# A change to a kernel

A Trainium2 kernel in raw Bass. Each change is traced through the code before it is run; then its result is given, and at the end why.

## The inputs

From the reference program:

~~~python
D_MODEL = 1024
BATCH = 1
SEQ = 256
DEPTH = 2
PLE_DIM = 256
N_EVEN = (DEPTH + 1) // 2
N_ODD = DEPTH // 2
DA_HEADS = 4
DA_HEAD_DIM = 64
DA_V_DIM = 2 * DA_HEAD_DIM
DA_QK_WIDTH = DA_HEADS * 2 * DA_HEAD_DIM
DA_WIDTH = DA_HEADS * DA_V_DIM
ROPE_THETA = 500000.0
ROT_DIM = DA_HEAD_DIM // 4
Q_BLOCK = 128
SC_WIDTH = 512
SC_WIDTH_CONV = 3
EVEN_IN_WIDTH = 3 * DA_QK_WIDTH // 2 * 2 // 2 * 0 + DA_QK_WIDTH * 2 + DA_WIDTH + 3 * SC_WIDTH
GM_WIDTH = D_MODEL
GM_GROUPS = 8
GM_GROUP_CH = GM_WIDTH // GM_GROUPS
GM_CHUNK = 128
D_FF = 2816
N_EXPERTS = 8
TOP_K = 2
MOE_BLOCK = 256
RMS_EPS = 1e-6
LN_EPS = 1e-5
HEAD_DIM = 64
D_MIX = D_MODEL
N_MIXERS = 4
N_GROUP_HEADS = D_MIX // (N_MIXERS * HEAD_DIM)
QB = 128
NEG = -1e30
TINY = 1e-30
BIG = 1e9
SWA_HEADS = N_GROUP_HEADS
SWA_KV_HEADS = 2
SWA_WINDOW = 128
MLA_HEADS = N_GROUP_HEADS
MLA_Q_RANK = 3 * D_MODEL // 16
MLA_KV_RANK = D_MODEL // 8
MLA_NOPE = 64
MLA_ROPE = 32
MLA_V = 64
ROPE_THETA_2 = 10000.0
NSA_CMP_LEN = 32
def setup_inputs(seed=0):
    out = dict(first_inputs(seed))
    for name, value in second_inputs(seed + 1).items():
        if name != "x":
            out[name + "_2"] = value
    return out
def setup_inputs(seed=0):
    import zlib
    import numpy as np
    out = dict(_drawn_inputs(seed))
    spreads = {}
    factors = {'ln_ple': 3.44,
     'c_ln_b': 4.944,
     'norm_mix_g_2': 8.0,
     'norm_mlp_g_2': 4.542,
     'b_ada_2': 2.674,
     'swa_sinks_2': 28.112,
     'mla_q_norm_g_2': 8.0,
     'mla_kv_norm_g_2': 8.0,
     'nsa_cmp_pos_k_2': 8.0,
     'nsa_cmp_pos_v_2': 31.15,
     'nsa_cmp_k_w1_2': 4.334,
     'nsa_cmp_k_w2_2': 4.198,
     'final_norm_g_2': 8.293}
    for name, (base, spread) in spreads.items():
        noise = np.random.default_rng([zlib.crc32(name.encode()), seed]).standard_normal(out[name].shape)
        drawn = base * np.exp(spread * noise) if base else spread * noise
        out[name] = jnp.asarray(drawn.astype(out[name].dtype))
    for name, factor in factors.items():
        out[name] = (out[name] * factor).astype(out[name].dtype)
    return out
~~~

## The kernel

This version passes the check below. Parts that the changes do not touch are left out, as marked.

~~~python
import math
from contextlib import ExitStack
import numpy as np
import concourse.bass as bass
from concourse import mybir
F32 = mybir.dt.float32
F32R = mybir.dt.float32r
I32 = mybir.dt.int32
U32 = mybir.dt.uint32
ALU = mybir.AluOpType
ACT = mybir.ActivationFunctionType
AX = mybir.AxisListType
P = 128
D = 1024
S = 256
KT = D // P
QB = S // P
BANK = 512
# ... lines 19 to 21 left out
PAIRS = 3
# ... lines 23 to 28 left out
NCMP = S // 16 - 1
RMS_EPS = 1e-6
# ... lines 31 to 45 left out
W_QK = 0
W_V = W_QK + 4
W_BCH = W_V + 2
W_OUT0 = W_BCH + 6
# ... lines 50 to 62 left out
def stream_order():
# ... lines 64 to 66 left out
    for n in range(SLOTS):
        if n in hosts:
            host, first, put = hosts[n], n, 0
        if host is not None:
# ... lines 71 to 88 left out
def buffers_of_halves():
    moe = range(2 * W_MOE, 2 * W_PLE1)
    buffer = [(m - moe.start) % MOE_PAIRS if m in moe else m % PAIRS for m in range(2 * SLOTS)]
    held, before = {}, []
# ... lines 93 to 97 left out
def reach(done):
    m = done
    while m < 2 * SLOTS and BEFORE[m] < done:
        m += 1
    return m
# ... lines 103 to 115 left out
COLS = {}
_at = 0
for _n, _w in [("gain", 80), ("subln", 1), ("conv", 12), ("invf", 1), ("bs", 8), ("router", 64),
# ... lines 119 to 123 left out
NCOLS = _at
FIRST_COLS = COLS["cmpw2"][0]
NORM_AT = {k: i for i, k in enumerate((0, 1, 2, 3, 5, 6, 7, 8, 9))}
GAINED_AT = {4: 0, 6: 4, 7: 8, 8: 12, 9: 16}
OWN_TILES, ACT_TILES = (0, 1, 4, 5), (2, 3, 6, 7)
SQUARES = (2, 3, 3, 3, 3, 2, 4, 3, 3, 3, 3)
# ... lines 130 to 136 stand in the diff
def mix_bank(block_layer, g):
    return 6 + g % 2 if block_layer is None else 6
def head_of(kind, u):
    return 2 * (u % 2) + u // 2 if kind in ("moba", "nsac", "nsas", "nsaw") else u
GROUP_BASE = [0, 4, 16]
# ... lines 142 to 145 left out
def build(nc, a, out):
    stream, consts, pos, lam_in, ln_rows, w_s, sinks, bada_rows, fin_row, x_in = (
        a[n] for n in ("stream", "consts", "pos", "lam", "ln_rows", "w_s", "sinks", "bada_rows", "fin_row", "x"))
    with ExitStack() as ctx:
# ... lines 150 to 153 left out
        ps = ctx.enter_context(nc.psum_tensor("ps", [P, 8, BANK], F32))
        ring = sb("ring", [P, RING, SLOT])
        w_hi = sb("w_hi", [P, PAIRS, HALF], F32R)
        w_lo = sb("w_lo", [P, PAIRS, HALF], F32R)
        x_hi = sb("x_hi", [P, KT, S], F32R)
        x_lo = sb("x_lo", [P, KT, S], F32R)
        h_hi = sb("h_hi", [P, 2, BANK], F32R)
        h_lo = sb("h_lo", [P, 2, BANK], F32R)
        resid = sb("resid", [P, QB, D])
        xT = sb("xT", [P, KT, S])
# ... lines 164 to 169 left out
        stat = sb("stat", [P, 16])
        neghalf = sb("neghalf", [P, 8])
        soft = sb("soft", [P, 4, 4, 4])
        csilu = sb("csilu", [P, KT])
# ... lines 174 to 178 left out
        sub8 = sb("sub8", [P, 1])
# ... lines 180 to 195 left out
        def col(name, a=0, n=None):
            lo, hi = COLS[name]
            return con[:, lo + a:(lo + a + n if n is not None else hi)]
        ident = col("ident")
        zqk = arena[:, 0:2048].rearrange("p (t s) -> p t s", s=S)
        zbch = arena[:, 2048:5120].rearrange("p (t s) -> p t s", s=S)
        v1 = arena[:, 5120:6144].rearrange("p (b n) -> p b n", b=QB)
        cos0, sin0 = arena[:, 6144:6400], arena[:, 6400:6656]
# ... lines 204 to 259 left out
        root_asked = sem("root_asked")
        root_ready = sem("root_ready")
# ... lines 262 to 277 left out
        roped = sem("roped")
# ... lines 279 to 289 left out
        catT_ready = sem("catT_ready")
        catT_hi = sem("catT_hi")
        catT_kept = sem("catT_kept")
# ... lines 293 to 369 left out
        def rep(ap, n):
            return ap.unsqueeze(1).broadcast_to([ap.shape[0], n, ap.shape[1]])
# ... lines 372 to 396 left out
        def _(pe):
# ... lines 398 to 405 left out
            def keep_warm(n, b):
                for _ in range(n):
                    pe.matmul(ps[:, b, :], x_hi[:, 6, 0:P], x_lo[:, 4:6, :].rearrange("p a s -> p (a s)"),
                              start=True, stop=True)
            def rowsT(k):
                def turn(t, f):
                    at = ps[:, 4 + f // 2, (f % 2) * S + t * P:(f % 2) * S + (t + 1) * P]
                    c = slice(f * P, (f + 1) * P)
                    return pe.transpose(at, (resid if k == 6 else rows)[:, t, c], ident)
# ... lines 415 to 419 left out
                for f in range(4):
                    turn(0, f)
                scaled(2)
                for f in range(KT):
                    if f == 4:
                        for late in range(4, KT):
                            turn(0, late)
                        scaled(3)
                    last = turn(1, f)
                    if f % 2:
                        last.then_inc(rowsT_ready, 1)
                if k != 4:
                    unsplit[0] = KT * NORM_AT[k]
            def x_tile(k):
                if unsplit[0] is not None:
                    pe.wait_ge(normed, unsplit[0] + k + 1)
                    if k == KT - 1:
                        unsplit[0] = None
            def feature_tile(m, b, i):
                w = half_slot(m, KT)
                for k in range(KT):
                    x_tile(k)
                    last = product(ps[:, b, i * S:(i + 1) * S], [v[:, k, :] for v in w],
                                   (x_hi[:, k, :], x_lo[:, k, :]), k == 0, k == KT - 1)
# ... lines 444 to 451 left out
            def row_tile(m, lhs, b0, start, stop):
                w = half_slot(m, 1)
                for t in range(QB):
                    row_part(w, t, lhs, b0, start, stop)
                    if t == 1:
                        row_end[0].then_inc(half_done, 1)
            def row_part(w, t, lhs, b0, start, stop):
                for h in range(2):
                    row_end[0] = product(ps[:, b0 + 2 * t + h, :], [v[:, t * P:(t + 1) * P] for v in lhs],
                                            [v[:, 0, h * BANK:(h + 1) * BANK] for v in w], start, stop)
            def last_rows(m, lhs, b0, start):
                w = []
                for t in range(QB):
                    for n in range(len(lhs)):
                        if t == 0:
                            w.append(half_slot(m + n, 1))
                        row_part(w[n], t, lhs[n], b0, start and n == 0, n == len(lhs) - 1)
                        if t == 1:
                            row_end[0].then_inc(half_done, 1)
                    if t == 0:
                        row_end[0].then_inc(first_rows, 1)
            def row_product(n0, b0, branch=False, at_four=None):
                whole = KT - 3 if branch else KT
                for k in range(whole):
                    if k == 4 and at_four is not None:
                        at_four()
                    x_tile(k)
                    row_tile(2 * n0 + k, (x_hi[:, k, :], x_lo[:, k, :]), b0, k == 0, k == KT - 1)
                if branch:
                    last_rows(2 * n0 + whole, [(x_hi[:, k, :], x_lo[:, k, :]) for k in range(whole, KT)], b0, False)
            def value_rows(n0, b0=4, between=None):
                for k in range(KT):
                    if k == 4 and between is not None:
                        between()
                    if k % 2 == 0:
                        w = half_slot(2 * n0 + k // 2, 2)
                    for t in range(QB):
                        last = product(ps[:, b0 + t, :], [v[:, k, t * P:(t + 1) * P] for v in (x_hi, x_lo)],
                                       [v[:, k % 2, :] for v in w], k == 0, k == KT - 1)
                    if k % 2:
                        last.then_inc(half_done, 1)
            def cat_transpose(tiles_):
                for t in range(QB):
                    for half in range(tiles_ // 4):
# ... lines 496 to 499 left out
                        last.then_inc(catT_ready, 1)
            def attention_parts(layer):
                groups = attention_groups(layer)
                base = GROUP_BASE[0 if layer is None else layer + 1]
                def scores(i):
                    kind, qb, hg = groups[i]
                    g = base + i
                    b = score_bank(layer, g, i)
                    if i >= 1 and (layer is None or i <= TAIL):
                        pe.wait_ge(max_ready, g)
                    elif i >= 2:
                        pe.wait_ge(max_ready, g - 1)
                    kw = NCMP if kind == "nsac" else P * (qb + 1)
                    qs = slice(qb * P, (qb + 1) * P)
                    for u in range(4):
                        if kind == "diff":
                            r, h = 64 * (u // 2), 2 * hg + u % 2
                            q, k = zqk[r:r + 64, h, qs], zqk[r:r + 64, 4 + h, 0:kw]
                        elif kind == "swa":
                            r = 64 * (u // 2)
                            q, k = zT[r:r + 64, T_SWAQ + u % 2, qs], zT[r:r + 64, T_SWAK, 0:kw]
                        elif kind == "moba":
                            r = 64 * (u // 2)
                            q, k = zT[r:r + 64, T_MOBQ + u % 2, qs], zT[r:r + 64, T_MOBK + u % 2, 0:kw]
                        elif kind == "mla":
# ... lines 525 to 533 left out
                def transposes(i):
                    kind, qb, hg = groups[i]
# ... lines 536 to 538 left out
                    nkb = 1 if kind == "nsac" else qb + 1
# ... lines 540 to 546 left out
                def mix(i):
                    kind, qb, hg = groups[i]
# ... lines 549 to 598 left out
            def down(n, j, ready, first, final):
                pe.wait_ge(hid_ready, ready(j))
                lhs = [[v[:, j % 2, kk * S:(kk + 1) * S] for v in (h_hi, h_lo)] for kk in range(2)]
                if final:
                    last_rows(2 * n, lhs, 4, False)
                    return
                for kk in range(2):
                    row_tile(2 * n + kk, lhs[kk], 4, first and kk == 0, False)
# ... lines 607 to 617 left out
            def ada_columns(l, p0):
                for part in (p0, p0 + 1):
                    for f in range(KT):
                        c = KT * part + f
# ... lines 622 to 632 left out
            def rotations():
                pe.wait_ge(projT_kept, 4)
                pe.wait_ge(tables_in, 16)
                for t in range(8):
                    last = pe.matmul(ps[:, 4 + t // 2, (t % 2) * S:(t % 2 + 1) * S], col("rot0"), zqk[:, t, :],
# ... lines 638 to 640 left out
            value_rows(W_V, 0, rotations)
            def gate_tile(s, i):
                if i == 0 and s >= 2:
                    pe.wait_ge(projT_kept, 4 + s - 1)
                feature_tile(2 * (W_BCH + s) + i, 2 + s % 2, i)
            scores, transposes, mix = attention_parts(None)
            pe.wait_ge(roped, 1)
            pe.wait_ge(vrows_kept, 1)
# ... lines 649 to 664 stand in the diff
            swiglu(W_FFN0)
            def ple(layer, n0):
                row_product(n0, 0)
                pe.wait_ge(ple_split, layer + 1)
                last_rows(2 * (n0 + 4), [[v[:, 0, k * S:(k + 1) * S] for v in (h_hi, h_lo)] for k in range(2)], 4, True)
# ... lines 670 to 692 left out
            pe.wait_ge(catT_kept, 6)
# ... lines 694 to 696 left out
            for t in range(QB):
                for k in range(KT):
                    last = pe.matmul(ps[:, 0, t * 8:(t + 1) * 8], xT[:, k, t * P:(t + 1) * P],
                                     col("router", k * 8, 8), start=k == 0, stop=k == KT - 1)
# ... lines 701 to 717 left out
            def moe_up(m, k0, s, c0):
                w = half_slot(m, 2)
                for i in range(2):
                    k = k0 + i
                    last = product(ps[:, s % 2, :], [v[:, k, c0:c0 + P] for v in (x_hi, x_lo)],
                                   [v[:, i, :] for v in w], k == 0, k == KT - 1)
# ... lines 724 to 785 left out
            def expert(w, turn_, x):
# ... lines 787 to 800 left out
                def turn(j):
                    pe.wait_ge(w.hid_ready, e(J1, j + 1))
                    for i in range(2):
                        c = 256 * (j % 2) + i * P
                        last = pe.transpose(ps[:, 2, c:c + P], hid_rows[:, j % 2, i * P:(i + 1) * P], ident)
                    last.then_inc(w.hidT_ready, 1)
# ... lines 807 to 852 left out
            for l in range(2):
# ... lines 854 to 975 left out
                pe.wait_ge(catT_kept, 10 + 4 * l)
# ... lines 977 to 990 left out
        def _(dve):
            steps = [0]
            def link(ins):
                steps[0] += 1
                ins.then_inc(dve_step, 1)
                dve.wait_ge(dve_step, steps[0])
# ... lines 997 to 1015 left out
            def split_to(m_end):
                for m in range(split_at[0], min(m_end, split_end[0])):
                    if m % 2 == 0:
                        for slot in ada_before(m // 2):
                            fold(slot)
                    dve.wait_ge(hi_ready, m + 1)
                    a = m % 2 * HALF
                    hi, lo = half_buffer(m)
                    q = PLACE["work", m // 2]
                    dve.tensor_tensor(lo, ring[:, q % RING, a:a + HALF], hi.bitcast(F32), ALU.subtract)\
                        .then_inc(lo_ready, 1)
                    split_at[0] = m + 1
# ... lines 1028 to 1033 left out
            roots = [0]
            def root(src, n, scale, eps):
                dve.tensor_scalar(stat[:, 0:n], src, scale, eps, ALU.mult, ALU.add).then_inc(root_asked, 1)
                roots[0] += 1
                dve.wait_ge(root_ready, roots[0])
# ... lines 1039 to 1041 left out
            def ask_root(k, t):
# ... lines 1043 to 1048 left out
                elif t == 0:
                    if SQUARES[k] == 2:
                        link(dve.tensor_tensor_reduce(out=rows[:, 0, :], in0=resid[:, 0, :], in1=resid[:, 0, :],
                                                      scale=1.0, scalar=0.0, op0=ALU.mult, op1=ALU.add,
# ... lines 1053 to 1062 left out
                ins.then_inc(root_asked, 1)
# ... lines 1064 to 1066 left out
            def scale(k, t):
                dve.wait_ge(root_ready, asked[t])
# ... lines 1069 to 1084 left out
            def norm(k, gain, shift=None, next_half=None, before=None, between=None):
# ... lines 1086 to 1106 left out
                for f in range(KT):
                    for ahead_ in turns.get(f, ()):
                        modulate(ahead_)
                    dve.wait_ge(normed_hi, KT * NORM_AT[k] + (f + 1 if shift is not None else f // 2 * 2 + 2))
                    hi = x_hi[:, f, :].bitcast(F32)
# ... lines 1112 to 1121 left out
            def gain(k):
# ... lines 1123 to 1149 left out
            def attention_parts(layer):
                groups = attention_groups(layer)
                base = GROUP_BASE[0 if layer is None else layer + 1]
                def soften(i):
                    kind, qb, hg = groups[i]
# ... lines 1155 to 1159 left out
                    scale = 96.0 ** -0.5 if kind == "mla" else 0.125
# ... lines 1161 to 1165 left out
                    else:
                        table = {"swa": col("window", qb * S, kw), "nsac": col("nsac", qb * NCMP, NCMP)}
# ... lines 1168 to 1178 left out
                    if kind == "nsac":
                        dve.tensor_scalar(m, m, GUARD, -scale, ALU.max, ALU.mult).then_inc(max_ready, 1)
                    else:
                        dve.tensor_scalar(m, m, -scale, None, ALU.mult).then_inc(max_ready, 1)
                def finish(i):
                    kind, qb, hg = groups[i]
# ... lines 1185 to 1189 left out
                    w = P if kind == "diff" else 64
                    src = ps[:, mix_bank(layer, g), 0:4 * w].rearrange("p (u n) -> p u n", u=4)
                    if kind == "diff":
# ... lines 1193 to 1196 left out
                        link(dve.tensor_tensor(rows[:, qb, hg * S:(hg + 1) * S], xT[:, 0, :], xT[:, 1, :], ALU.add))
                        return
                    m0 = {"swa": 0, "mla": 256, "moba": 768}.get(kind, 512)
                    dst = rows[:, qb, m0:m0 + 256].rearrange("p (u n) -> p u n", u=4)
                    if kind.startswith("nsa"):
                        b = "csw".index(kind[3])
                        if (kind, qb) == ("nsas", 0):
                            dve.wait_ge(gates_ready, layer + 1)
                        link(dve.tensor_tensor(coef, rden, gates[:, qb, 4 * b:4 * b + 4], ALU.mult))
# ... lines 1206 to 1232 left out
            def hidden(j, ready, done, paired):
                split_to(2 * done + PAIRS)
# ... lines 1235 to 1237 left out
                if paired:
                    slots_done(done)
                    other = ps[:, 2 * p + 1, :]
                if hids[0]:
                    dve.wait_ge(hid_ready, hids[0])
                link(dve.tensor_tensor(ff[:, 2, :], acth[:, p, :], other, ALU.mult))
                split(h_hi[:, p, :], h_lo[:, p, :], ff[:, 2, :]).then_inc(hid_ready, 1)
                hids[0] += 1
            def keep_cat(count, before, gain=None):
                for n in range(count):
                    dve.wait_ge(catT_hi, before + n + 1)
                    t, h = (n, 0) if count == 2 else (n // 2, n % 2)
                    at = slice(None), slice(4 * h, 4 * h + 4), slice(t * P, (t + 1) * P)
                    src = ps[:, 4 + 2 * t + h, :].rearrange("p (f s) -> p f s", f=4)
                    hi = x_hi[at].bitcast(F32)
                    if gain is None:
                        ins = dve.tensor_tensor(x_lo[at], src, hi, ALU.subtract)
                    else:
                        ins = dve.scalar_tensor_tensor(out=x_lo[at], in0=src, scalar=gain, in1=hi,
                                                       op0=ALU.mult, op1=ALU.subtract)
                    ins.then_inc(catT_kept, 1)
# ... lines 1259 to 1263 left out
            def scale_columns(l, i):
                dve.wait_ge(ada_taken, 2 * l + i + 1)
                dve.scalar_tensor_tensor(out=modg[:, i, :], in0=ada[:, 16 * i + 8:16 * i + 16], scalar=1.0,
                                         in1=gain(6 + 2 * l + i), op0=ALU.add, op1=ALU.mult).then_inc(modg_ready, 1)
# ... lines 1268 to 1272 left out
            scale(0, 0)
            norm(0, gain(0), next_half=1)
            split_to(PAIRS + 1)
# ... lines 1276 to 1281 left out
            split_to(PAIRS + 2)
# ... lines 1283 to 1292 left out
            split_to(PAIRS + 4)
            for i in range(2):
                link(dve.tensor_tensor_reduce(out=rows[:, 0, 0:64], in0=lamv[:, 128 * i:128 * i + 64],
                                              in1=lamv[:, 128 * i + 64:128 * i + 128], scale=1.0, scalar=0.0,
                                              op0=ALU.mult, op1=ALU.add, accum_out=lam[:, i:i + 1]))
            dve.memset(lam[:, 4:8], 1.0).then_inc(lam_asked, 1)
            split_to(2 * W_V + PAIRS)
            dve.wait_ge(lam_exp, 1)
            link(dve.tensor_tensor(lam[:, 0:1], lam[:, 3:4], lam[:, 2:3], ALU.subtract))
            link(dve.tensor_scalar(lam[:, 0:1], lam[:, 0:1], -LAMBDA_INIT, None, ALU.add))
            for i in (6, 7):
                dve.tensor_copy(lam[:, i:i + 1], lam[:, 0:1])
            link(dve.tensor_scalar(sub8[:, :], col("subln"), 1.0 - LAMBDA_INIT, None, ALU.mult))
            dve.wait_ge(tables_in, 16)
            dve.wait_ge(rot_ready, 1)
# ... lines 1308 to 1329 stand in the diff
                                                       scalar=col("conv", 3 * i + tap, 1), in1=zh[:, i, lag:S],
                                                       op0=ALU.mult, op1=ALU.add)
                    link(ins)
            soften, finish = attention_parts(None)
            soften(0)
            for i in range(4):
                split_to(reach(2 * (W_BCH + i)))
                if i >= 1:
# ... lines 1338 to 1366 stand in the diff
            norm(1, gain(1), next_half=2 * (W_OUT0 + 4) + 2)
            for j in range(J1):
                hidden(j, lambda j: j + 1, W_FFN0 + swiglu_up(j) + 1, True)
            def split_ple(layer):
                split(h_hi[:, 0, :], h_lo[:, 0, :], col("ple", 2 * S * layer, 2 * S)).then_inc(ple_split, 1)
            add_branch(2, W_FFN0 + 3 * J1)
            norm(2, gain(2), next_half=2 * W_PLE0 + 1)
            split_ple(0)
            def ple(layer, k, last=None):
# ... lines 1376 to 1378 left out
                for t in range(QB):
# ... lines 1380 to 1383 left out
                    for half in range(2):
# ... lines 1385 to 1389 left out
                        if last is not None and half == 1:
# ... lines 1391 to 1394 left out
                scale(k, 0)
# ... lines 1396 to 1399 left out
            norm(3, gain(3), next_half=2 * W_CIN + 1, between=both_columns)
# ... lines 1401 to 1403 left out
            for t in range(QB):
# ... lines 1405 to 1409 left out
                link(dve.tensor_copy(stat[:, 8 + t:9 + t], mv[:, t, 1:2]))
            root(stat[:, 8:10], 2, 1.0, LN_EPS)
            dve.wait_ge(ln_in, 16 * 3)
            for t in range(QB):
                link(dve.tensor_scalar(v_rows[:, t, :], v_rows[:, t, :], mv[:, t, 0:1], stat[:, t:t + 1],
                                       ALU.subtract, ALU.mult))
# ... lines 1416 to 1427 left out
            keep_cat(4, 2)
            add_branch(4, W_COUT + 4, first_half=1)
            norm(4, gain(4))
# ... lines 1431 to 1477 left out
            def take(w, counts, c0=0):
                for h in range(2):
                    dve.wait_ge(w.gathered_hi, counts[h])
                    f = slice(4 * h, 4 * h + 4)
                    dve.tensor_tensor(x_lo[:, f, c0:c0 + P], ps[:, 6 + h, :].rearrange("p (f c) -> p f c", f=4), x_hi[:, f, c0:c0 + P].bitcast(F32),
                                      ALU.subtract).then_inc(w.gathered_lo, 1)
            def moe_lo(s):
                dve.wait_ge(moe.hidT_hi, s + 1)
                c = 256 * (s % 2)
                dve.tensor_tensor(h_lo[:, s % 2, 0:256], ps[:, 2, c:c + 256], h_hi[:, s % 2, 0:256].bitcast(F32),
                                  ALU.subtract).then_inc(moe.hidT_lo, 1)
# ... lines 1489 to 1525 left out
            def expert(w, turn, x, at):
                def e(per, plus):
                    return turn * (2 * per) + (x * per + plus)
                def ahead(halves):
                    for m in range(at[0], min(x * EH + halves + PAIRS, BODY)):
                        dve.wait_ge(w.hi_ready, turn * BODY + (2 * w.first + m + 1))
                        a = m % 2 * HALF
                        dve.tensor_tensor(w_lo[:, m % PAIRS, :], ring[:, m // 2 % RING, a:a + HALF],
                                          w_hi[:, m % PAIRS, :].bitcast(F32), ALU.subtract).then_inc(w.lo_ready, 1)
                        at[0] = m + 1
                def lo(j):
                    dve.wait_ge(w.hidT_hi, e(J1, j + 1))
                    c = 256 * (j % 2)
                    dve.tensor_tensor(h_lo[:, j % 2, 0:256], ps[:, 2, c:c + 256], h_hi[:, j % 2, 0:256].bitcast(F32),
                                      ALU.subtract).then_inc(w.hidT_lo, 1)
# ... lines 1541 to 1681 left out
        def _(act):
            steps = [0]
            def link(ins):
                steps[0] += 1
                ins.then_inc(act_step, 1)
                act.wait_ge(act_step, steps[0])
            split_at, split_end = [0], [2 * W_PLE1]
            def split_to(m_end):
                for m in range(split_at[0], min(m_end, split_end[0])):
                    q, a = PLACE["work", m // 2], m % 2 * HALF
                    act.wait_ge(landed[q % RING], 16 * (q // RING + 1))
                    if BEFORE[m] >= 0:
                        act.wait_ge(half_done, BEFORE[m] + 1)
                    act.activation(half_buffer(m)[0], ring[:, q % RING, a:a + HALF], ACT.Copy).then_inc(hi_ready, 1)
                    split_at[0] = m + 1
# ... lines 1697 to 1699 left out
            def square(src, junk, n):
                act.activation(junk, src, ACT.Square, accum_out=stat[:, n:n + 1]).then_inc(squared, 1)
# ... lines 1702 to 1723 left out
            def norm_hi(k, splits=None, between=None):
# ... lines 1725 to 1737 left out
                for f in range(KT):
                    if k < 6:
                        ins = act.activation(x_hi[:, f, :], tile_(f), ACT.Copy, scale=col("gain", 8 * k + f, 1))
                    else:
# ... lines 1742 to 1747 left out
                        ins = act.activation(x_hi[:, f, :], xT[:, f, :], ACT.Copy)
# ... lines 1749 to 1757 left out
            def keep_tiles(dst, count, n0, first=0):
                for s in range(first, count):
                    slots_done(n0 + s + 1)
                    act.activation(dst[:, 2 * s:2 * s + 2, :].rearrange("p a s -> p (a s)"),
                                   ps[:, s % 4, :], ACT.Copy).then_inc(projT_kept, 1)
            def keep_input(n0, s):
# ... lines 1764 to 1766 left out
                if t != T_KC:
                    ins = act.activation(zT[:, t:t + 2, :], src, ACT.Copy)
                else:
                    for half, to in ((0, 0), (0, 1), (1, 0), (1, 1)):
                        t = (T_KC, T_VC)[half]
                        ins = act.activation(zT[64 * to:64 * to + 64, t:t + 2, :],
                                             src[64 * half:64 * half + 64], ACT.Copy)
                ins.then_inc(projT_kept, 1)
            def attention_parts(layer):
                groups = attention_groups(layer)
                base = GROUP_BASE[0 if layer is None else layer + 1]
                def exps(i):
                    kind, qb, hg = groups[i]
                    g = base + i
                    kw = NCMP if kind == "nsac" else P * (qb + 1) + (kind == "swa")
                    act.wait_ge(max_ready, g + 1)
                    for u in range(4):
                        o = head_of(kind, u)
                        sc = score[:, g % 2, u, 0:kw]
                        ins = act.activation(sc, sc, ACT.Exp, bias=soft[:, g % 4, 0, u:u + 1],
                                             scale=96.0 ** -0.5 if kind == "mla" else 0.125,
                                             accum_out=soft[:, g % 4, 1, o:o + 1])
                    ins.then_inc(exp_ready, 1)
                def keep(i):
                    kind, qb, hg = groups[i]
                    g = base + i
                    nkb = 1 if kind == "nsac" else qb + 1
# ... lines 1794 to 1797 left out
                    act.activation(probT[0:kp, g % 2, 0:4 * nkb, :].rearrange("p a b -> p (a b)"),
                                   bank(4, 2)[0:kp, 0:4 * nkb * P], ACT.Copy).then_inc(probT_kept, 1)
                return exps, keep
            def attention_rest(parts, first, count):
                exps, keep = parts
                for i in range(first, count):
                    keep(i)
                    if i + 2 < count:
                        exps(i + 2)
            def keep_cat(count, before, gain=None):
                for n in range(count):
                    act.wait_ge(catT_ready, before + n + 1)
                    t, half = (n, 0) if count == 2 else (n // 2, n % 2)
                    act.activation(x_hi[:, 4 * half:4 * half + 4, t * P:(t + 1) * P],
                                   ps[:, 4 + 2 * t + half, :].rearrange("p (f s) -> p f s", f=4),
                                   ACT.Copy, scale=1.0 if gain is None else gain).then_inc(catT_hi, 1)
            def activations(j, done, func, paired):
                slots_done(done)
# ... lines 1816 to 1819 left out
            keep_tiles(zqk, 4, W_QK)
            act.wait_ge(angles_ready, 1)
            act.activation(sin0, ang, ACT.Sin).then_inc(sines_ready, 1)
            act.activation(cos0, turns, ACT.Sin).then_inc(sines_ready, 1)
            act.wait_ge(lam_asked, 1)
            act.activation(lam[:, 2:4], lam[:, 0:2], ACT.Exp).then_inc(lam_exp, 1)
            slots_done(W_V + 2)
            act.activation(v1.rearrange("p b n -> p (b n)"), bank(0, 2), ACT.Copy).then_inc(vrows_kept, 1)
            def keep_gate_tile(s):
                slots_done(W_BCH + s + 1)
                t = BCH_TILE[s]
                act.activation(zbch[:, t:t + 2, :].rearrange("p a s -> p (a s)"), ps[:, 2 + s % 2, :], ACT.Copy)\
                    .then_inc(projT_kept, 1)
            exps, keep = attention_parts(None)
            exps(0)
            for i in range(4):
                split_to(reach(2 * (W_BCH + i)))
                keep(i)
                split_to(reach(2 * (W_BCH + i) + 1))
                if i + 1 < 4:
# ... lines 1840 to 1847 stand in the diff
            norm_hi(1, 2 * (W_OUT0 + 4) + PAIRS)
            for j in range(J1):
                activations(j, W_FFN0 + swiglu_up(j) + 1, ACT.Silu, True)
            def ple(layer):
                slots_done((W_PLE0, W_PLE1)[layer] + 4)
                for b in range(4):
                    act.activation(rows[:, b // 2, (b % 2) * BANK:(b % 2 + 1) * BANK], ps[:, b, :], ACT.Sigmoid)\
                        .then_inc(ple_gated, 1)
            def keep_gates(l, banks):
                for n in range(4):
                    act.wait_ge(gates_summed, 4 * l + n + 1)
                    act.activation(grow[:, n // 2, n % 2 * BANK:(n % 2 + 1) * BANK], ps[:, banks[n], :], ACT.Copy)\
                        .then_inc(gates_kept, 1)
            split_to(2 * W_PLE0 + 1)
            norm_hi(2, 2 * W_PLE0 + PAIRS, lambda: keep_gates(0, (0, 1, 2, 3)))
            ple(0)
            split_to(2 * W_CIN + 1)
            norm_hi(3, 2 * W_CIN + PAIRS)
# ... lines 1866 to 1876 left out
            keep_cat(4, 2)
            split_to(2 * (W_COUT + 4) + 1)
            square_rows(4, 2 * (W_COUT + 4) + PAIRS)
# ... lines 1880 to 1882 left out
            def take(w, counts, c0=0):
                for h in range(2):
                    act.wait_ge(w.gather_ready, counts[h])
                    f = slice(4 * h, 4 * h + 4)
                    act.activation(x_hi[:, f, c0:c0 + P], ps[:, 6 + h, :].rearrange("p (f c) -> p f c", f=4), ACT.Copy)\
                        .then_inc(w.gathered_hi, 1)
            def moe_hi(s):
                act.wait_ge(moe.hidT_ready, s + 1)
                c = 256 * (s % 2)
                act.activation(h_hi[:, s % 2, 0:256], ps[:, 2, c:c + 256], ACT.Copy).then_inc(moe.hidT_hi, 1)
            def keep_y(e):
                slots_done(down_slot(e * J1 + J1 - 1) + 1)
                for h in range(2):
                    act.activation(y_hi[:, h * BANK:(h + 1) * BANK], ps[:, 4 + h, :], ACT.Copy).then_inc(moe.y_kept, 1)
            def moe_step(s):
# ... lines 1898 to 1901 left out
                if s >= 1:
                    split_to(reach(2 * (n + 1)))
# ... lines 1904 to 1906 left out
                if j == 5:
                    act.wait_ge(moe.selT_ready, e + 1)
                    act.activation(pickT, ps[:, 3, 0:256], ACT.Copy).then_inc(moe.selT_kept, 1)
# ... lines 1910 to 1917 left out
            def expert(w, turn, x, at):
                def e(per, plus):
                    return turn * (2 * per) + (x * per + plus)
                def ahead(halves):
                    for m in range(at[0], min(x * EH + halves + PAIRS, BODY)):
# ... lines 1923 to 1925 left out
                        if m >= PAIRS:
                            act.wait_ge(w.done, turn * BODY + (2 * w.first + m + 1 - PAIRS))
# ... lines 1928 to 1930 left out
                def done(halves):
                    ahead(halves)
                    act.wait_ge(w.done, turn * BODY + (2 * w.first + x * EH + halves))
                ahead(0)
                def hi(j):
                    act.wait_ge(w.hidT_ready, e(J1, j + 1))
                    c = 256 * (j % 2)
                    act.activation(h_hi[:, j % 2, 0:256], ps[:, 2, c:c + 256], ACT.Copy).then_inc(w.hidT_hi, 1)
# ... lines 1939 to 1968 left out
            for l in range(2):
# ... lines 1970 to 1979 left out
                act.activation(v2.rearrange("p b n -> p (b n)"), bank(4, 2), ACT.Copy).then_inc(vrows_kept, 1)
# ... lines 1981 to 1987 left out
                def keep_queries():
                    act.wait_ge(half_done, h0 + 2 * B_SMALL + 1)
                    act.activation(qm.rearrange("p h s -> p (h s)"), bank(2, 2), ACT.Copy).then_inc(mlaheads_kept, 1)
# ... lines 1991 to 1994 left out
                def keep_values():
                    act.wait_ge(half_done, h0 + 2 * B_SMALL + 2)
                    act.activation(vm.rearrange("p b n -> p (b n)"), bank(2), ACT.Copy).then_inc(mlaheads_kept, 1)
# ... lines 1998 to 2001 left out
                def keep_columns():
                    act.wait_ge(cmpT_ready, l + 1)
                    act.activation(hidc[:, :, 0:NCMP], ps[:, 7, 0:32].rearrange("p (v n) -> p v n", v=2)[:, :, 0:NCMP],
                                   ACT.Copy).then_inc(cmpact_ready, 1)
                def keep_blocks():
                    act.wait_ge(cmp_ready, l + 1)
                    link(act.activation(kcmp[:, 0:NCMP], ps[:, 7, 32:32 + NCMP], ACT.Copy))
                    act.activation(vcmp[0:NCMP, :], ps[0:NCMP, 7, 64:128], ACT.Copy).then_inc(cmp_kept, 1)
# ... lines 2010 to 2038 left out
        def _(pool):
            pool.memset(neghalf[:, :], -0.5).then_inc(pool_step, 1)
            pool.wait_ge(pool_step, 1)
            roots = [0]
            def root(at, w):
                pool.wait_ge(root_asked, roots[0] + 1)
                pool.tensor_tensor(stat[:, at:at + w], stat[:, at:at + w], neghalf[:, 0:w], ALU.pow)\
                    .then_inc(root_ready, 1)
                roots[0] += 1
# ... lines 2048 to 2052 left out
            pool.wait_ge(roped, 1)
# ... lines 2054 to 2090 left out
def lay_out(i):
# ... lines 2092 to 2116 left out
    for l in range(2):
# ... lines 2118 to 2130 left out
        sq = z["swaq"]
# ... lines 2132 to 2247 left out
~~~

## The check

Each version is built for the chip and then run in the instruction-level simulator with its race detector on. The run must end, and the outputs must be finite and agree with the reference within bounds. A version can fail by a data race, a semaphore race, a deadlock, NaN or inf, wrong values, a read of memory that it has not written, or a refusal by the build. The simulator fills memory that was never written with NaN and refuses most reads of bytes that still belong to an earlier tile.

## Change 1, to the kernel above

~~~diff
--- before.py
+++ after.py
@@ -130,7 +130,7 @@
 NORMS = ["mix0", "ffn0", "ple0", "mix1", "ffn1", "ple1", "b0mix", "b0mlp", "b1mix", "b1mlp"]
 def attention_groups(block_layer):
     if block_layer is None:
-        return [("diff", qb, hg) for qb in range(QB) for hg in range(2)]
+        return [("diff", qb, hg) for hg in range(2) for qb in range(QB)]
     return [(kind, qb, 0) for kind in ("swa", "moba", "nsas", "nsaw", "mla", "nsac") for qb in range(QB)]
 def score_bank(block_layer, g, i):
     return 0 if block_layer is None or i <= TAIL else 2 * (g % 2)
@@ -649,16 +649,19 @@
             scores(0)
             for i in range(4):
                 gate_tile(i, 0)
+                if i == 1:
+                    pe.wait_ge(roped, 2)
                 if i + 1 < 4:
                     scores(i + 1)
                 transposes(i)
                 gate_tile(i, 1)
                 mix(i)
-            for s in (4, 5):
-                for i in range(2):
-                    gate_tile(s, i)
+            gate_tile(4, 0)
+            gate_tile(4, 1)
+            gate_tile(5, 0)
             pe.wait_ge(heads_ready, 1)
             cat_transpose(4)
+            gate_tile(5, 1)
             pe.wait_ge(catT_kept, 2)
             row_product(W_OUT0, 4, branch=True, at_four=lambda: pe.wait_ge(conv_ready, 1))
             rowsT(1)
@@ -1308,22 +1311,28 @@
             dve.wait_ge(sines_ready, 2)
             rot = bank(4, 4).rearrange("p (t s) -> p t s", s=S)
             rtmp = rows[:, :, :].rearrange("p b (t s) -> p (b t) s", s=S)
-            link(dve.tensor_tensor(rtmp, rot, rep(sin0, 8), ALU.mult))
-            split_to(2 * W_V + PAIRS + 1)
-            link(dve.tensor_tensor(zqk, zqk, rep(cos0, 8), ALU.mult))
-            split_to(2 * W_V + PAIRS + 2)
-            dve.tensor_tensor(zqk, zqk, rtmp, ALU.add).then_inc(roped, 1)
+            def heads_of(v, j):
+                return v.rearrange("p (a h) s -> p a h s", a=2)[:, :, 2 * j:2 * j + 2, :]
+            def table(v):
+                return rep(v, 4).rearrange("p (a h) s -> p a h s", a=2)
+            def rope(j, middle):
+                r, z = heads_of(rtmp, j), heads_of(zqk, j)
+                link(dve.tensor_tensor(r, heads_of(rot, j), table(sin0), ALU.mult))
+                middle()
+                link(dve.tensor_tensor(z, z, table(cos0), ALU.mult))
+                dve.tensor_tensor(z, z, r, ALU.add).then_inc(roped, 1)
+            rope(0, lambda: split_to(2 * W_V + PAIRS + 1))
             split_to(reach(2 * W_BCH))
             zb, zc, zh = zbch[:, 0:4, :], zbch[:, 4:8, :], zbch[:, 8:12, :]
-            def convolve(j, splits):
+            def gate_branch(j):
                 dve.wait_ge(projT_kept, 4 + 2 * j + 2)
                 pair = slice(2 * j, 2 * j + 2)
                 link(dve.tensor_tensor(zc[:, pair], zc[:, pair], zh[:, pair], ALU.mult))
                 for i in range(2 * j, 2 * j + 2):
                     ins = dve.tensor_scalar(zh[:, i, :], zc[:, i, :], col("conv", 3 * i + 2, 1), None, ALU.mult)
                 link(ins)
+            def convolve(j):
                 for tap in (1, 0):
-                    split_to(splits[tap])
                     lag = 2 - tap
                     for i in range(2 * j, 2 * j + 2):
                         ins = dve.scalar_tensor_tensor(out=zh[:, i, lag:S], in0=zc[:, i, 0:S - lag],
@@ -1338,29 +1347,39 @@
                     finish(i - 1)
                 if i + 1 < 4:
                     soften(i + 1)
+                if i == 0:
+                    rope(1, lambda: split_to(reach(2 * W_BCH + 1)))
+                elif i == 2:
+                    gate_branch(0)
+                elif i == 3:
+                    convolve(0)
                 split_to(reach(2 * (W_BCH + i) + 1))
-                if i == 3:
-                    convolve(0, (0, 0))
+            gate_branch(1)
             finish(3)
             heads = rows[:, :, 0:512].rearrange("p b (h n) -> p b h n", h=4)
             sq = xT[:, 0:4, :].rearrange("p (b a) (h n) -> p b (a h) n", b=2, h=2)
             for t in range(QB):
-                link(dve.tensor_tensor(sq[:, t], heads[:, t], heads[:, t], ALU.mult))
+                ins = dve.tensor_tensor(sq[:, t], heads[:, t], heads[:, t], ALU.mult)
+            link(ins)
+            split_to(reach(2 * (W_BCH + 4)))
             link(dve.tensor_reduce(stat[:, 8:16], sq.rearrange("p b h n -> p (b h) n"), AX.X, ALU.add))
-            root(stat[:, 8:16], 8, 1.0 / P, RMS_EPS)
+            dve.tensor_scalar(stat[:, 0:8], stat[:, 8:16], 1.0 / P, RMS_EPS, ALU.mult, ALU.add).then_inc(root_asked, 1)
+            roots[0] += 1
+            split_to(reach(2 * (W_BCH + 4) + 1))
+            dve.wait_ge(root_ready, roots[0])
             for t in range(QB):
                 ins = dve.tensor_tensor(heads[:, t], heads[:, t], bc(stat[:, 4 * t:4 * t + 4], P), ALU.mult)
                 if t == 0:
                     link(ins)
             ins.then_inc(heads_ready, 1)
             split_to(reach(2 * (W_BCH + 5)))
-            convolve(1, (0, 0))
+            keep_cat(2, 0, sub8[:, 0:1])
+            split_to(reach(2 * (W_BCH + 5) + 1))
+            convolve(1)
             split_to(reach(2 * (W_BCH + 6)))
-            keep_cat(2, 0, sub8[:, 0:1])
-            split_to(reach(2 * W_OUT0 + 1))
             dve.wait_ge(projT_kept, 10)
             link(dve.tensor_tensor(zh, zh, zb, ALU.mult))
-            split_to(reach(2 * W_OUT0 + 2))
+            split_to(reach(2 * W_OUT0 + 1))
             split(x_hi[:, 4:8, :], x_lo[:, 4:8, :], zh).then_inc(conv_ready, 1)
             dve.wait_ge(csilu_ready, 1)
             add_branch(1, W_OUT0 + 4, first_half=1)
@@ -1840,8 +1859,9 @@
                     exps(i + 1)
                 keep_gate_tile(i)
             keep_gate_tile(4)
+            split_to(reach(2 * (W_BCH + 5)))
+            keep_cat(2, 0, sub8[:, 0:1])
             keep_gate_tile(5)
-            keep_cat(2, 0, sub8[:, 0:1])
             act.wait_ge(bias_clear, 1)
             act.dma_start(acc_gates[0:1, :], bada_rows[0:1, :]).then_inc(bada_in, 16)
             split_to(2 * (W_OUT0 + 4) + 1)
~~~

### Trace

1. The diff, hunk by hunk.
 - `attention_groups(None)`: order becomes (qb,hg) = (0,0), (1,0), (0,1), (1,1).
 - PE loop: adds `pe.wait_ge(roped, 2)` at i == 1. The gate tail becomes (4,0), (4,1), (5,0), wait on `heads_ready`, `cat_transpose(4)`, then `gate_tile(5, 1)`. The tail touches banks 2, 3, 4 and 6, `x_hi`, `x_lo`, `catT_ready`, `half_done`.
 - DVE rope: one pass over eight tiles becomes `rope(0, …)` and `rope(1, …)`, over `zqk`, `rows`, banks 4 to 7, `cos0`, `sin0`; `roped` now counts to 2.
 - DVE conv: `convolve` is split into `gate_branch` and `convolve`, over `zbch`, `projT_kept`.
 - DVE head norm: `root` is written inline with splits between; the order of `keep_cat` and `convolve(1)` changes. It touches `stat`, `xT`, `rows`, `x_lo`, `catT_kept`.
 - ACT tail: `split_to(reach(2 * (W_BCH + 5)))` and `keep_cat` move ahead of `keep_gate_tile(5)`, touching `x_hi`, `catT_hi`, `projT_kept`.

2. Group order against the halves of the rope. `scores` reads `h = 2 * hg + u % 2` and `4 + h`: hg 0 uses tiles 0, 1, 4, 5; hg 1 uses 2, 3, 6, 7. `heads_of(v, j)` splits eight tiles as (a=2, h=4) and takes `2j:2j+2`, so j=0 gives 0, 1, 4, 5 and j=1 gives 2, 3, 6, 7. Groups 0 and 1 need only `roped` 1. Group 2 is scored at i=1, after `pe.wait_ge(roped, 2)`. The sets match, and `finish` addresses by qb and hg, so results land in the same columns as before.

3. Do early transposes overwrite rotation data still to be read? Tile t was rotated into bank 4 + t // 2, so `rope(1)` reads banks 5 and 7. `transposes(0)` has qb=0, nkb=1; the evacuation `bank(4, 2)[0:kp, 0:4*nkb*P]` covers 512 columns, bank 4 only. `mix(0)` uses bank 6 (`mix_bank` returns 6). Both hold tiles of j=0, already consumed. `transposes(1)` has qb=1 and uses banks 4 and 5, but it follows the wait on `roped` 2. The new group order is what makes this safe.

4. Does `rope(1)` collide in `rows` with `finish`? `rtmp` for j=1 is columns 512:1024 of both row blocks; `finish` for diff writes `hg * S:(hg + 1) * S`, columns 0:512. They are disjoint. In `zqk` the PE reads tiles 0, 1, 4, 5 while DVE writes 2, 3, 6, 7. Also disjoint.

5. Operands of `rope`. `r`, `z`, `heads_of(rot, j)` and `table(...)` are [P, 2, 2, 256], with dim 0 the partition and three free dims; the rotation product reads one PSUM tensor and one SBUF tensor. The Trainium skill's VectorE limit of one PSUM tensor input is kept.

6. Does `pool.wait_ge(roped, 1)` still protect what it protected? `roped` now reaches 1 before `rope(1)` has read `cos0` and `sin0`. What Pool does next is left out, so nothing is concluded from it.

7. Deadlock at `roped` 2? With W = `W_BCH`, DVE at i=0 runs `soften(1)`, then `rope(1, split_to(reach(2W+1)))`. That split needs half 2W finished by PE, which is `gate_tile(0, 0)`, and the hi split by ACT after `keep(0)`, which needs `transposes(0)`. Both stand on PE before the wait on `roped` 2. No cycle shows.

8. Conv halves. `gate_branch(0)` at i=2 waits for `projT_kept` 6, met by ACT's `keep_gate_tile(1)` after `exps(2)`, which needs `soften(2)` done by DVE at i=1. `gate_branch(1)` waits for 8, met by `keep_gate_tile(3)` after PE's `gate_tile(3, 1)`; PE reaches that without anything from `gate_branch(1)`. `link` closes each product before its reader.

9. Inline root. `stat[:, 8:16]` is linked before the `tensor_scalar`; `root_asked` is incremented once, `roots[0]` rises once, and DVE waits for that count before reading `stat[:, 0:8]`. The protocol equals the printed lines of `root`. The squares `sq[:, 0]` and `sq[:, 1]` share one link on the second. The two writes are disjoint and DVE is a strict FIFO, so the link on the later one covers both.

10. The PE tail: who still reads `x_hi`? `gate_tile(5, 1)` calls `feature_tile(2 * (W_BCH + 5) + 1, 3, 1)`. Its loop `for k in range(KT)` reads `(x_hi[:, k, :], x_lo[:, k, :])` for k = 0 to 7: the normed input of the layer. In the new order these sixteen tiles are read after `cat_transpose(4)`.

11. Who writes `x_hi` at that time? ACT's `keep_cat(2, 0, …)` waits `act.wait_ge(catT_ready, before + n + 1)`, values 1 and 2, then writes `x_hi[:, 4 * half:4 * half + 4, t * P:(t + 1) * P]`. With count 2, `t, half = (n, 0)`, so n=0 writes `x_hi[:, 0:4, 0:128]` and n=1 writes `x_hi[:, 0:4, 128:256]`. These are tiles k = 0 to 3, exactly what `gate_tile(5, 1)` reads first. DVE's `keep_cat` then writes the same region of `x_lo` after `catT_hi`.

12. Is there a wait between them? `catT_ready` is incremented inside `cat_transpose`, on `last` of each group, and `gate_tile(5, 1)` is issued later, so that semaphore says nothing about its reads. In the old order every gate tile preceded `cat_transpose`; the Trainium skill states that matmuls start and complete in program order, so `catT_ready` then implied all reads of the normed input were over. That implication is lost.

13. Other ways the order could be restored? On ACT, the code before `keep_cat` is `keep_gate_tile(4)` (`slots_done(W_BCH + 5)`, halves through 2W+9) and `split_to(reach(2W+10))`; neither waits for half 2W+11. `keep_gate_tile(5)`, which does wait for that half, now comes after `keep_cat`. On DVE, the split before `keep_cat` is `reach(2 * (W_BCH + 5))`, which does not wait for half 2W+11 either. On PE, `pe.wait_ge(catT_kept, 2)` follows `gate_tile(5, 1)`, so it orders neither. `x_tile` only concerns `normed` from the earlier norm. Nothing orders the reads with the writes.

14. Could the buffers differ? `x_hi` and `x_lo` are single tensors [P, KT, S] with no second copy, and `keep_cat` and `feature_tile` name the same ones. The overlap is real. Where ACT wins, the last gate tile multiplies attention output instead of normed input, so values would also be wrong.

15. The rest of the tail. PE needs halves 2W+10 and 2W+11; ACT's `reach(2W+10)` covers them before it blocks on `catT_ready`, and DVE splits 2W+10 and 2W+11 before `heads_ready`. No deadlock appears. `cat_transpose` writes banks 4 and 6, while `gate_tile(5, 1)` writes bank 3, so PSUM is clean.

16. Weighing. The unordered access of `x_hi[:, 0:4]` (and `x_lo[:, 0:4]`) between PE's `gate_tile(5, 1)` and the `keep_cat` of ACT and DVE is present on every schedule and does not depend on left-out lines. Wrong values are a consequence of it. The Pool wait on `roped` is only an open question. The forecast is a data race on `x_hi`.

Verdict before the run: it fails with a data race (chance of passing: 4 in 100).

### Result

The version failed with a data race.

~~~text
RaceCondition: Single-core race (core 0)
WRITE(x_hi) without proper synchronization with prior op READ(x_hi) which is PE instruction #603, but this WRITE is only synchronized with PE instructions through #596.
Prior Instruction I-2223 :  PE Matmult out=[dt.float32@ps_set+1792:[[4096, 128], [1, 256]]] in=[dt.float32r@x_hi_set:[[2048, 128], [1, 256]], dt.float32r@w_lo_set+2048:[[3072, 128], [1, 128]]] start_tensor_calc=False stop_tensor_calc=False tile_size=(128, 128) tile_position=(0, 0) 
Current Instruction I-20080 : ACT Activation wait:S[catT_ready]>=1 out=[dt.float32r@x_hi_set:[[2048, 128], [256, 4], [1, 128]]] in=[dt.float32@ps_set+2048:[[4096, 128], [1, 512]], 0, dt.float32@sub8_set:[[1, 128], [1, 1]], 0] func=ActivationFunctionType.Copy  update:S[catT_hi]++1
~~~

## Trying a fix

Steps 10 to 13 found it. PE #603 writes `ps_set+1792`, bank 3's second half, so it is `gate_tile(5, 1)`; the ACT write, waiting on `catT_ready` 1, is ordered only through #596. The tile's reads must precede the increments of `catT_ready`, which cures ACT and DVE together.

~~~diff
--- before.py
+++ after.py
@@ -660,7 +660,7 @@
             gate_tile(4, 1)
             gate_tile(5, 0)
+            gate_tile(5, 1)
             pe.wait_ge(heads_ready, 1)
             cat_transpose(4)
-            gate_tile(5, 1)
             pe.wait_ge(catT_kept, 2)
             row_product(W_OUT0, 4, branch=True, at_four=lambda: pe.wait_ge(conv_ready, 1))
~~~

With `gate_tile(5, 1)` ahead of `cat_transpose(4)`, `catT_ready` again implies that its reads of `x_hi` and `x_lo` are over, and `catT_hi` carries that to DVE. Its half 2W+11 needs no `heads_ready`: ACT and DVE likely split it earlier, so no cycle should arise. No count changes. The remaining risk is a second fault in left-out lines, such as Pool's work after `roped` 1, though its early timing makes that unlikely. Chance of passing: 88 in 100.

The patched version passed the check.

The run confirms the new order; no chip ran the patched version. The patch cures the fault and keeps change 1's other hunks. It gives up the overlap of `gate_tile(5, 1)` with the wait for `catT_kept`. Bank 3 alone does not name the tile, as `gate_tile(1, 1)` and `gate_tile(3, 1)` write its second half too. Both of those stand before `cat_transpose(4)`, while #603 comes after #596, the last PE instruction that the wait for `catT_ready` 1 covers; that leaves `gate_tile(5, 1)`. "must precede": a wait for that half before both `keep_cat` writes would also do. The early split was a guess.

## Why change 1 failed

The rule that decides the case is in the code and the Trainium skill's architecture page: engines run in parallel and only semaphores order them. Before change 1 all gate tiles preceded `cat_transpose(4)`, so that `catT_ready` covered their reads, and ACT also ran `keep_gate_tile(5)`, which waits for the last of them, before `keep_cat`. A chip could thus multiply attention output in place of normed input; not run.

The trace in hindsight. The last sentence of step 3 proves false: it says that the new group order is what makes the early transposes safe. In the old order groups 0 and 1 both have qb=0 and would stay in bank 4. The new order brings the use of bank 5 forward to `transposes(1)`, and the wait on `roped` 2 protects it; the new order is needed for the scores of step 2. The forecast does not rest on that sentence. Steps 10 to 13 decided it. The matching `x_lo` overlap with DVE in steps 11 and 16 is not reported, since the run stopped at the first race; the patched version orders that write too, through `catT_hi`. Step 6 rested on left-out Pool lines and stayed open; the patched version passed with `pool.wait_ge(roped, 1)` unchanged, so the check found no fault there. Steps 13 and 15 lean on the left-out lines of `slots_done` and of the `BEFORE` table, so step 16 goes too far in saying that the unordered access does not depend on left-out lines; the message of the run settles it.

To carry over. When a producer's semaphore also served as proof that earlier reads on the same engine were over, and a reader is moved behind that increment, check every writer that is ordered by that semaphore, directly or through a later one as DVE is through `catT_hi`, for overlap with the moved read, and look for another wait that orders the two.
